# A change to a kernel

A Trainium2 kernel in Tile. Each change is traced through the code before it is run; then its result is given, and at the end why.

## The inputs

From the reference program:

~~~python
D_MODEL = 1024
BATCH = 1
SEQ = 2048
DEPTH = 1
N_META = 16
BLOCK = 128
PAD = BLOCK - N_META
HEAD_DIM = 64
SB_HEADS = 8
SB_WIDTH = SB_HEADS * HEAD_DIM
SWA_Q_HEADS = 16
SWA_KV_HEADS = 2
SWA_GROUP = SWA_Q_HEADS // SWA_KV_HEADS
SWA_WIDTH = SWA_Q_HEADS * HEAD_DIM
SWA_KV_WIDTH = SWA_KV_HEADS * HEAD_DIM
WINDOW = 128
ROPE_THETA = 10000.0
RMS_EPS = 1e-6
SPLITS = (SB_WIDTH, SB_WIDTH, SB_WIDTH, SWA_WIDTH, SWA_KV_WIDTH, SWA_KV_WIDTH, SB_WIDTH, SWA_WIDTH, D_MODEL, D_MODEL)
IN_COLS = sum(SPLITS)
kernel_name = "hybrid_stickbreak_swa_sink_gated"
_drawn_inputs = setup_inputs
def setup_inputs(seed: int = 0) -> dict:
    key = jax.random.key(seed)
    ks = jax.random.split(key, 10)
    f32 = jnp.float32
    x = jax.random.normal(ks[0], (BATCH, SEQ, D_MODEL), f32)
    meta_tokens = jax.random.normal(ks[1], (N_META, D_MODEL), f32)
    norm_gain = 1.0 + 0.02 * jax.random.normal(ks[2], (DEPTH, D_MODEL), f32)
    w_in = jax.random.normal(ks[3], (DEPTH, D_MODEL, IN_COLS), f32) * D_MODEL ** -0.5
    w_branch_sb = jax.random.normal(ks[4], (DEPTH, SB_WIDTH, D_MODEL), f32) * SB_WIDTH ** -0.5
    w_branch_swa = jax.random.normal(ks[5], (DEPTH, SWA_WIDTH, D_MODEL), f32) * SWA_WIDTH ** -0.5
    w_out = jax.random.normal(ks[6], (DEPTH, D_MODEL, D_MODEL), f32) * D_MODEL ** -0.5
    attn_sinks = jax.random.normal(ks[7], (DEPTH, SWA_Q_HEADS), f32)
    final_norm_gain = 1.0 + 0.02 * jax.random.normal(ks[8], (D_MODEL,), f32)
    return {"x": x, "meta_tokens": meta_tokens, "norm_gain": norm_gain, "w_in": w_in,
            "w_branch_sb": w_branch_sb, "w_branch_swa": w_branch_swa, "w_out": w_out,
            "attn_sinks": attn_sinks, "final_norm_gain": final_norm_gain}
def setup_inputs(seed=0):
    import zlib
    import numpy as np
    out = dict(_drawn_inputs(seed))
    spreads = {}
    factors = {'meta_tokens': 4.942, 'norm_gain': 8.0, 'attn_sinks': 8.0, 'final_norm_gain': 3.0}
    for name, (base, spread) in spreads.items():
        noise = np.random.default_rng([zlib.crc32(name.encode()), seed]).standard_normal(out[name].shape)
        drawn = base * np.exp(spread * noise) if base else spread * noise
        out[name] = __import__('jax').numpy.asarray(drawn.astype(out[name].dtype))
    for name, factor in factors.items():
        out[name] = (out[name] * factor).astype(out[name].dtype)
    return out
~~~

## The kernel

This version passes the check below.

~~~python
from contextlib import ExitStack
import concourse.bass as bass
import concourse.tile as tile
from concourse import mybir
from concourse._compat import with_exitstack
F32 = mybir.dt.float32
F32R = mybir.dt.float32r
I32 = mybir.dt.int32
AF = mybir.ActivationFunctionType
ALU = mybir.AluOpType
AX = mybir.AxisListType
PSUM = bass.MemoryType.PSUM
DRAM = bass.MemoryType.DRAM
P = 128
D = 1024
KT = D // P
SEQ = 2048
NM = 16
GT = 512
RW = GT + NM
NB = SEQ // P
EPS = 1e-6
LT = 5
XS = 4
QB = 4
MID = 3
XP = (3, 7)
HS = True
SR = 1.05
ULAG = 3
AB = 6
QW = 6.0
C_SBQ, C_SBK, C_SBV, C_SWQ, C_SWK, C_SWV, C_SBZ, C_SWZ, C_GSB, C_GSW = (
    0, 512, 1024, 1536, 2560, 2688, 2816, 3328, 4352, 5376)
def f32(ap):
    return ap.bitcast(F32)
@with_exitstack
def tile_kernel(ctx, tc, x, xt, meta, metat, gain, w_in, w_sb, w_sw, w_out, sinks, fgain,
                cost, sint, ident_c, sel_c, out):
    nc = tc.nc
    V, A, G, T = nc.vector, nc.scalar, nc.gpsimd, nc.tensor
    def DMA(dst, src):
        nc.sync.dma_start(*(t.bitcast(F32) if t.dtype == F32R else t for t in (dst, src)))
    ctx.enter_context(tc.manual_schedule(engines={mybir.EngineType.PE}))
    cp = ctx.enter_context(tc.tile_pool(name="const", bufs=1, side="left"))
    dp = ctx.enter_context(tc.tile_pool(name="dram", bufs=1, space=DRAM))
    pp = ctx.enter_context(tc.tile_pool(name="ps", bufs=1, space=PSUM))
    def ps(tag):
        return pp.tile([P, 512], F32, tag=tag, name="ps_" + tag, bufs={"g": 2, "z": 2, "zm": 1, "t": 2, "o": 1}[tag])
    A.preload_act_table_set("natural_log_exp_and_others")
    ident = cp.tile([P, P], F32, name="ident")
    DMA(ident, ident_c)
    gn = cp.tile([P, KT], F32, name="gn")
    DMA(gn, gain.rearrange("o (k p) -> p (o k)", p=P))
    sel = cp.tile([P, 2, P], I32, name="sel")
    skb = cp.tile([P, 16], F32, name="skb")
    def late_consts():
        for i in range(2):
            DMA(sel[:, i, :], sel_c)
        DMA(skb, sinks.to_broadcast([P, 16]))
    vm = cp.tile([P, 4, 2, P], F32R, name="vm")
    wm = [cp.tile([P, GT], F32R, name=f"wm{i}") for i in range(2)]
    vn = cp.tile([P, 4], F32, name="vn")
    vf = cp.tile([P, 16], F32, name="vf")
    mx = cp.tile([P, KT, 48], F32R, name="mx")
    for t in (vm, mx):
        V.memset(f32(t), 0.0)
    def dram(name, shape, dt=F32):
        return dp.tile(shape, dt, tag=name, name=name)
    qd = [[dram(f"qd{p}_{g}", [2, P, GT], F32R) for g in range(4)] for p in range(4)]
    kd = [[dram(f"kd{p}_{g}", [2, P, GT + (NM if g == 3 else 0)], F32R) for g in range(4)] for p in range(4)]
    vd = [[dram(f"vd{p}_{g}", [2, P, 4, P], F32R) for g in range(4)] for p in range(4)]
    zs = [[dram(f"zs{p}_{g}", [P, GT]) for g in range(4)] for p in range(4)]
    zw = [[dram(f"zw{p}_{g}", [P, GT]) for g in range(4)] for p in range(8)]
    gs = [[dram(f"gs{p}_{g}", [P, GT]) for g in range(4)] for p in range(8)]
    gw = [[dram(f"gw{p}_{g}", [P, GT]) for g in range(4)] for p in range(8)]
    od = [[dram(f"od{p}_{g}", [P, GT]) for g in range(4)] for p in range(4)]
    ow = [[dram(f"ow{p}_{g}", [P, GT]) for g in range(4)] for p in range(8)]
    ksv = dram("ksv", [P, 4, P], F32R)
    vsv = dram("vsv", [P, 2 * P], F32R)
    vsplit, hsplit = [False], [True]
    def split(h, l, src):
        if hsplit[0]:
            A.copy(h, src)
        else:
            G.tensor_scalar(h, src, 1.0, 1.0, op0=ALU.mult, op1=ALU.mult)
        (V if vsplit[0] else G).tensor_tensor(l, src, f32(h), op=ALU.subtract)
    def evac_split(h, l, acc, scale=1.0):
        A.activation(h, acc, AF.Copy, scale=scale)
        V.scalar_tensor_tensor(l, acc, scale, f32(h), op0=ALU.mult, op1=ALU.subtract)
    def rsqrt(r, ssq, pool):
        V.tensor_scalar(ssq, ssq, 1.0 / D, EPS, op0=ALU.mult, op1=ALU.add)
        A.activation(r, ssq, AF.Ln)
        A.activation(r, r, AF.Exp, scale=-0.5)
        t = pool.tile([P, 4], F32, tag="nwt", name="nwt", bufs=2)[:r.shape[0], :r.shape[1]]
        V.tensor_tensor(t, r, r, op=ALU.mult)
        V.tensor_tensor(t, t, ssq, op=ALU.mult)
        V.tensor_scalar(t, t, -0.5, 1.5, op0=ALU.mult, op1=ALU.add)
        V.tensor_tensor(r, r, t, op=ALU.mult)
    clock = [0.0]
    def weave(main, side, ratio, credit=0.0):
        for c in main:
            clock[0] += c
            credit = min(credit + c * ratio, 6.0)
            while credit > 0:
                n = next(side, None)
                if n is None:
                    credit = float("-inf")
                    break
                if n == 0:
                    credit = 0.0
                    break
                credit -= n
        return credit
    def chain(*gens):
        for g in gens:
            yield from g
    def drain(*gens):
        for _ in chain(*gens):
            pass
    wp = ctx.enter_context(tc.tile_pool(name="w", bufs=1, side="right"))
    kept = {}
    put_off, ready = [], {}
    def weights(c0, w=w_in):
        if c0 in ready:
            return ready.pop(c0)
        n = w.shape[2]
        wh, wl = (wp.tile([P, KT, P], F32R, tag=t, name=t, bufs=3)[:, :n, :] for t in ("wh", "wl"))
        key = w.name, c0
        if key in kept:
            for t, k in zip((wh, wl), kept.pop(key)):
                DMA(t, k)
            return wh, wl
        raw = wp.tile([P, KT, P], F32, tag="raw", name="raw", bufs=2)[:, :n, :]
        DMA(raw, w[c0 // P])
        split(wh, wl, raw)
        kept[key] = [dram(f"{t}_{w.name}_{c0}", [P, n, P], F32R) for t in "hl"]
        for t, k in zip((wh, wl), kept[key]):
            if put_off is None:
                DMA(k, t)
            else:
                put_off.append((k, t))
        return wh, wl
    cst = ExitStack()
    def rings():
        lp = cst.enter_context(tc.tile_pool(name="cl", bufs=1, side="left"))
        return lambda dt=F32R: lp.tile([P, GT], dt, tag="L", name="ringl", bufs=32)
    def gated(src, zz, k, g, ring, stg):
        a, b = stg(), stg()
        DMA(a, src[k][g])
        DMA(b, zz[k][g])
        V.tensor_tensor(a, a, b, op=ALU.mult)
        h, l = ring(), ring()
        A.copy(h, a)
        V.tensor_tensor(l, a, f32(h), op=ALU.subtract)
        return h, l
    def finish(ringl, osw, first):
        cp = cst.enter_context(tc.tile_pool(name="wb", bufs=1, side="right"))
        banks = iter(range(1 << 30))
        def bank():
            return ps("gzt"[next(banks) % 3])
        def ringr(dt=F32R):
            return cp.tile([P, GT], dt, tag="R", name="ringr", bufs=32)
        def small(tag, bufs):
            return cp.tile([P, GT], F32, tag=tag, name=tag, bufs=bufs)
        fg = cp.tile([P, D], F32, name="fg")
        DMA(fg, fgain.to_broadcast([P, D]))
        def project(acc, ws, ox):
            nk = len(ox)
            for k in range(nk):
                (wh, wl), (h, l) = ws, ox[k]
                T.matmul(acc, lhsT=wh[:, k, :], rhs=h, start=k == 0, stop=False)
                T.matmul(acc, lhsT=wh[:, k, :], rhs=l, start=False, stop=False)
                T.matmul(acc, lhsT=wl[:, k, :], rhs=h, start=False, stop=k == nk - 1)
        for half, groups in enumerate(halves):
            part, merged, wo = {}, {}, {}
            def out_weights(k, ch):
                raw = small("a", AB)
                DMA(raw, w_out[0, k * P:(k + 1) * P, ch * GT:(ch + 1) * GT])
                h, l = wo[k, ch] = ringr(), ringr()
                A.copy(h, raw)
                V.tensor_tensor(l, raw, f32(h), op=ALU.subtract)
            osw2 = {}
            ws_of = {}
            order = [(d, g) for ds in ([0, 1, 2], *([d] for d in range(3, 8))) for g in groups for d in ds]
            for d, g in order:
                if d == 4 and g == groups[0]:
                    osb = {(k, g): gated(od, zs, k, g, ringr, lambda: small("a", AB)) for g in groups for k in range(4)}
                if d not in ws_of:
                    ws_of[d] = first if half == d == 0 else weights(d * P, w_sw)
                ws = ws_of[d]
                acc = bank()
                project(acc, ws, [osw[k, g] for k in range(8)])
                gt = small("gt", 3)
                DMA(gt, gw[d][g])
                part[d, g] = ringr(F32)
                V.tensor_tensor(part[d, g], acc, gt, op=ALU.mult)
            for d in range(8):
                ws = weights(d * P, w_sb)
                for g in groups:
                    acc = bank()
                    project(acc, ws, [osb[k, g] for k in range(4)])
                    gt = small("gt", 3)
                    DMA(gt, gs[d][g])
                    V.tensor_tensor(gt, acc, gt, op=ALU.mult)
                    V.tensor_tensor(gt, gt, part[d, g], op=ALU.add)
                    mh, ml = merged[d, g] = ringl(), ringl()
                    A.copy(mh, gt)
                    V.tensor_tensor(ml, gt, f32(mh), op=ALU.subtract)
                out_weights(d, 0)
            for k in range(KT):
                out_weights(k, 1)
            for g in groups:
                for t0 in range(0, 4, 2):
                    res, ssq = {}, {}
                    for ch in range(2):
                        cs = slice(ch * GT, (ch + 1) * GT)
                        for t in (t0, t0 + 1):
                            row = g * GT + t * P
                            if ch == 0:
                                res[t] = cp.tile([P, D], F32, tag="xr", name="res", bufs=3)
                                DMA(res[t], x[row:row + P, :])
                            acc = bank()
                            ts = slice(t * P, (t + 1) * P)
                            for k in range(KT):
                                (mh, ml), (wh, wl) = merged[k, g], wo[k, ch]
                                T.matmul(acc, lhsT=mh[:, ts], rhs=wh, start=k == 0, stop=False)
                                T.matmul(acc, lhsT=mh[:, ts], rhs=wl, start=False, stop=False)
                                T.matmul(acc, lhsT=ml[:, ts], rhs=wh, start=False, stop=k == KT - 1)
                            r = res[t][:, cs]
                            V.tensor_tensor(r, acc, r, op=ALU.add)
                            sq = cp.tile([P, GT], mybir.dt.bfloat16, tag="a", name="sq", bufs=AB)
                            if ch == 0:
                                ssq[t] = cp.tile([P, 2], F32, tag="ssq", name="ssq2", bufs=4)
                            A.activation(sq, r, AF.Square, accum_out=ssq[t][:, ch:ch + 1])
                    for t in (t0, t0 + 1):
                        row = g * GT + t * P
                        V.tensor_tensor(ssq[t][:, 0:1], ssq[t][:, 0:1], ssq[t][:, 1:2], op=ALU.add)
                        rs = cp.tile([P, 1], F32, tag="rs", name="rs2", bufs=4)
                        rsqrt(rs, ssq[t][:, 0:1], cp)
                        for ch in range(2):
                            cs = slice(ch * GT, (ch + 1) * GT)
                            V.scalar_tensor_tensor(res[t][:, cs], res[t][:, cs], rs, fg[:, cs], op0=ALU.mult, op1=ALU.mult)
                            if (half, g, t) == (1, groups[1], 3):
                                DMA(out[row:row + P, cs], res[t][:, cs])
                        if (half, g, t) != (1, groups[1], 3):
                            DMA(out[row:row + P, :], res[t])
                if half == 0:
                    g2 = halves[1][g - groups[0]]
                    osw2.update({(k, g2): gated(ow, zw, k, g2, ringl, lambda: small("a", AB)) for k in range(8)})
            osw = osw2
    fst = ExitStack()
    xp = fst.enter_context(tc.tile_pool(name="x", bufs=1, side="right"))
    tp = fst.enter_context(tc.tile_pool(name="tmp", bufs=1, side="right"))
    xh, xl = {}, {}
    def tmp(dt=F32, rows=P):
        return tp.tile([rows, GT], dt, tag="tmp", name="tmp", bufs=7)
    def ring_x(dt=F32):
        return tp.tile([P, GT], dt, tag="xs", name="xs", bufs=XS)
    def sums():
        return tp.tile([P, 2, 4], F32, tag="ssq", name="ssq", bufs=2)
    def squares(src, rows, n):
        ssq = sums()
        for i in range(n):
            for f in range(2):
                t = ring_x()
                DMA(t[:rows], src[i * rows:(i + 1) * rows, f * GT:(f + 1) * GT])
                A.activation(t[:rows], t[:rows], AF.Square, accum_out=ssq[:rows, f, i:i + 1])
        return ssq
    def scales(ssq, rows, n):
        V.tensor_tensor(ssq[:rows, 0, :n], ssq[:rows, 0, :n], ssq[:rows, 1, :n], op=ALU.add)
        rs = tp.tile([P, 4], F32, tag="rs", name="rs", bufs=2)
        rsqrt(rs[:rows, :n], ssq[:rows, 0, :n], tp)
        return rs
    def spread(rs, rows, n):
        acc = ps("t")
        for i in range(n):
            T.transpose(acc[:, i * rows:(i + 1) * rows], rs[:rows, i:i + 1].to_broadcast([rows, P]), ident[:rows, :rows])
        return acc[:, :n * rows]
    def group_scales(g):
        return scales(squares(x[g * GT:(g + 1) * GT, :], P, 4), P, 4)
    def scale_rows(rs, rb=None):
        if rb is None:
            rb = tp.tile([P, GT], F32, tag="rb", name="rb", bufs=1)
        A.copy(rb, spread(rs, P, 4))
        return rb
    def x_tiles(key, n):
        xh[key] = xp.tile([P, KT, GT], F32R, tag=f"xh{n}", name="xh")
        xl[key] = xp.tile([P, KT, GT], F32R, tag=f"xl{n}", name="xl")
    def normal(g, k, t, rb):
        V.scalar_tensor_tensor(t, t, gn[:, k:k + 1], rb, op0=ALU.mult, op1=ALU.mult)
        A.copy(xh[g][:, k, :], t)
        yield
        V.tensor_tensor(xl[g][:, k, :], t, f32(xh[g][:, k, :]), op=ALU.subtract)
    def prep(g, rs):
        x_tiles(g, g % 2)
        rb = scale_rows(rs)
        for k in range(KT):
            t = ring_x()
            DMA(t, xt[g, k])
            drain(normal(g, k, t, rb))
    def prep_meta(rs):
        t = ring_x()[:, :KT * NM].rearrange("p (k t) -> p k t", k=KT)
        DMA(t, metat.rearrange("(k p) t -> p k t", p=P))
        rows = spread(rs, NM, 1)
        V.tensor_tensor(t, t, gn.unsqueeze(2).to_broadcast([P, KT, NM]), op=ALU.mult)
        V.tensor_tensor(t, t, rows.unsqueeze(1).to_broadcast([P, KT, NM]), op=ALU.mult)
        A.copy(mx[:, :, 0:NM], t)
        V.tensor_tensor(mx[:, :, 32:], t, f32(mx[:, :, 0:NM]), op=ALU.subtract)
    def gemm(acc, w, g, pm=None):
        wh, wl = w
        for k in range(KT):
            T.matmul(acc, lhsT=wh[:, k, :], rhs=xh[g][:, k, :], start=k == 0, stop=False)
            T.matmul(acc, lhsT=wh[:, k, :], rhs=xl[g][:, k, :], start=False, stop=False)
            T.matmul(acc, lhsT=wl[:, k, :], rhs=xh[g][:, k, :], start=False, stop=k == KT - 1)
            if k < KT - 1 or pm is not None:
                yield 0.65
        if pm is not None:
            gemm_meta(pm, w)
    def gemm_meta(pm, w):
        for k in range(KT):
            for t in w:
                T.matmul(pm[:48, :P], lhsT=mx[:, k, :], rhs=t[:, k, :], start=k == 0 and t is w[0],
                         stop=k == KT - 1 and t is w[1])
    def meta_sum(pm):
        t = tmp(rows=NM)[:, :P]
        A.copy(t, pm[32:48, :P])
        V.tensor_tensor(t, pm[0:NM, :P], t, op=ALU.add)
        return t
    def meta_cols(ms, bank="zm"):
        tr = ps(bank)
        T.transpose(tr[:, :NM], ms, ident[:NM, :NM])
        return tr[:, :NM]
    def col_tile(w, g, use, first=False):
        acc = ps("g")
        pm = ps("zm") if first else None
        yield from gemm(acc, w, g, pm)
        use(g, acc, None if pm is None else meta_sum(pm))
        yield 0.65
    def sb_k(p):
        def use(g, acc, ms):
            h, l = tmp(F32R), tmp(F32R)
            evac_split(h, l, acc)
            for i, t in enumerate((h, l)):
                DMA(kd[p][g][i][:, :GT], t)
            if ms is not None:
                def later():
                    mc = meta_cols(ms, "zm" if p != 1 else "t")
                    h, l = tmp(F32R)[:, :NM], tmp(F32R)[:, :NM]
                    A.copy(h, mc)
                    V.tensor_tensor(l, mc, f32(h), op=ALU.subtract)
                    for i, t in enumerate((h, l)):
                        DMA(kd[p][3][i][:, GT:], t)
                pending.append(later)
        return weights(C_SBK + p * P), use, True
    def sb_q(p):
        def use(g, acc, ms):
            h, l = tmp(F32R), tmp(F32R)
            evac_split(h, l, acc, 0.125)
            DMA(qd[p][g][0], h)
            DMA(qd[p][g][1], l)
        return weights(C_SBQ + p * P), use, False
    def to_rows(acc, hv, lv):
        t = tmp()
        A.copy(t, acc)
        def later():
            tr = ps("zm")
            for i in range(4):
                T.transpose(tr[:, i * P:(i + 1) * P], t[:, i * P:(i + 1) * P], ident)
            evac_split(hv, lv, tr.rearrange("p (b a d) -> p b a d", b=4, a=2))
        return later
    def meta_rows(ms, hv, lv):
        mv = ms.rearrange("p (a d) -> p a d", a=2)
        A.copy(hv, mv)
        V.tensor_tensor(lv, mv, f32(hv), op=ALU.subtract)
    pending, soon = [], []
    def flush(queue):
        todo = queue[:]
        del queue[:]
        for f in todo:
            f()
    def flush_all():
        while soon or pending:
            flush(soon)
            flush(pending)
    def sb_v(p):
        def use(g, acc, ms):
            t, d = tmp(), tmp()
            A.copy(t, acc)
            V.tensor_tensor(d[:, :GT - 1], t[:, 1:], acc[:, :GT - 1], op=ALU.subtract)
            f0 = p % 2 * 8
            A.copy(vf[:, f0 + g % 2 * 4:f0 + g % 2 * 4 + 4], t.rearrange("p (b q) -> p b q", b=4)[:, :, 0])
            def join(nxt):
                V.tensor_tensor(d[:, GT - 1:], nxt, t[:, GT - 1:], op=ALU.subtract)
                if g % 2 == 0:
                    A.copy(vn[:, p:p + 1], t[:, 0:1])
            def rows():
                tr = ps("zm")
                for i in range(4):
                    T.transpose(tr[:, i * P:(i + 1) * P], d[:, i * P:(i + 1) * P], ident)
                vt = tp.tile([P, 4, 2, P], F32R, tag="vt", name="vt", bufs=1)
                evac_split(vt[:, :, :, 0:64], vt[:, :, :, 64:128], tr.rearrange("p (b a d) -> p b a d", b=4, a=2))
                DMA(vd[p][g].rearrange("a p b d -> p b a d"), vt)
            def firsts():
                tr = ps("zm")
                T.transpose(tr[:8, :P], vf[:, f0:f0 + 8], ident)
                vb = tmp(F32R)[:8, :2 * P].rearrange("p (a d) -> p a d", a=2)
                meta_rows(tr[:8, :P], vb[:, :, 0:64], vb[:, :, 64:128])
                DMA(vm[64 + 4 * g:72 + 4 * g, p], vb)
            def meta():
                mc = meta_cols(ms)
                m = tmp()
                mv, md = m[:, :NM + 1], m[:, 32:32 + NM]
                G.memset(mv[:, NM:], 0.0)
                A.copy(mv[:, :NM], mc)
                V.tensor_tensor(md, mv[:, 1:], mv[:, :NM], op=ALU.subtract)
                join(mv[:, 0:1])
                def turned():
                    tr = ps("t")
                    T.transpose(tr[:NM, :P], md, ident)
                    meta_rows(tr[:NM, :P], vm[0:NM, p, :, 0:64], vm[0:NM, p, :, 64:128])
                    A.copy(vm[32:32 + NM, p], f32(vm[0:NM, p]))
                    rows()
                soon.append(turned)
            if ms is None:
                join(vn[:, p:p + 1] if g % 2 else vf[:, f0 + 4:f0 + 5])
            pending.append(rows if ms is None else meta)
            if g % 2 == 0:
                pending.append(lambda: soon.append(firsts))
        return weights(C_SBV + p * P), use, "back"
    def gate(c0, dst, silu):
        def use(g, acc, ms):
            e = tmp()
            A.activation(e, acc, AF.Sigmoid)
            if silu:
                V.tensor_tensor(e, acc, e, op=ALU.mult)
            DMA(dst[g], e)
        return weights(c0), use, False
    def tiles_by_tile(makes, groups, meta=False):
        for mk in makes:
            w, use, wants = mk()
            for n, g in enumerate(reversed(groups) if wants == "back" else groups):
                yield from lagged(col_tile(w, g, use, meta and wants and n == 0))
    def by_group(ts, groups, meta=False):
        for n, g in enumerate(groups):
            for w, use, wants in ts:
                yield from lagged(col_tile(w, g, use, meta and wants and n == 0))
    def lagged(gen):
        for n, c in enumerate(gen):
            yield c
            if n in (1, 6):
                flush(soon if n == 1 else pending)
    def window(half, groups, sp):
        kk = sp.tile([P, 4, 9 * P], F32R, name="kk")
        vv = sp.tile([P, 9, 2, P], F32R, name="vv")
        ct = sp.tile([P, 2 * GT], F32, name="ct")
        sn = sp.tile([P, 2 * GT], F32, name="sn")
        DMA(ct, cost[:, groups[0] * GT:(groups[0] + 2) * GT])
        DMA(sn, sint[:, groups[0] * GT:(groups[0] + 2) * GT])
        if half == 0:
            cm = sp.tile([P, NM], F32, name="cm")
            sm = sp.tile([P, NM], F32, name="sm")
            DMA(cm, cost[:, SEQ:])
            DMA(sm, sint[:, SEQ:])
            V.memset(f32(kk[:, :, 8 * P:]), 0.0)
            V.memset(f32(vv[:, 8]), 0.0)
        else:
            DMA(kk[:, :, 8 * P:], ksv)
            DMA(vv[:, 8].rearrange("p a d -> p (a d)"), vsv)
        def rope(acc, c, s, t, u, scale):
            for o in range(0, P, 64):
                A.activation(u[o:o + 32], acc[o + 32:o + 64], AF.Copy, scale=scale)
                A.activation(u[o + 32:o + 64], acc[o:o + 32], AF.Copy, scale=scale)
            V.scalar_tensor_tensor(t, acc, scale, c, op0=ALU.mult, op1=ALU.mult)
            V.tensor_tensor(u, u, s, op=ALU.mult)
            G.tensor_tensor(t, t, u, op=ALU.add)
        def put_k(t, c0, n):
            cs = slice(c0, c0 + n)
            for a in range(2):
                r = slice(64 * a, 64 * a + 64)
                o = slice(64 - 64 * a, 128 - 64 * a)
                for d in (r, o):
                    A.copy(kk[d, 2 * a, cs], t[r])
                for d in (r, o):
                    V.tensor_tensor(kk[d, 2 * a + 1, cs], t[r], f32(kk[r, 2 * a, cs]), op=ALU.subtract)
        def cols(n):
            return slice(n * GT, (n + 1) * GT)
        def sw_k():
            def use(g, acc, ms):
                n = g - groups[0]
                t = tmp()
                rope(acc, ct[:, cols(n)], sn[:, cols(n)], t, tmp(), 1.0)
                put_k(t, n * GT, GT)
                if ms is not None:
                    def later():
                        t, u = (tmp()[:, :NM] for _ in range(2))
                        rope(meta_cols(ms), cm, sm, t, u, 1.0)
                        put_k(t, 8 * P, NM)
                    pending.append(later)
            return weights(C_SWK), use, True
        def sw_v():
            def use(g, acc, ms):
                n = g - groups[0]
                rows = to_rows(acc, vv[:, 4 * n:4 * n + 4, :, 0:64], vv[:, 4 * n:4 * n + 4, :, 64:128])
                def later():
                    rows()
                    if ms is not None:
                        meta_rows(ms, vv[:NM, 8, :, 0:64], vv[:NM, 8, :, 64:128])
                    if half == 0 and n == 0:
                        DMA(ksv, kk[:, :, 0:P])
                        DMA(vsv, vv[:, 0].rearrange("p a d -> p (a d)"))
                pending.append(later)
            return weights(C_SWV), use, True
        qs = {}
        def sw_q(p):
            def use(g, acc, ms):
                n = g - groups[0]
                t = tmp()
                rope(acc, ct[:, cols(n)], sn[:, cols(n)], t, tmp(), 0.125)
                q = sp.tile([P, 2, GT], F32R, tag="q", name="q", bufs=QB)
                for a in range(2):
                    r = slice(64 * a, 64 * a + 64)
                    o = slice(64 - 64 * a, 128 - 64 * a)
                    A.copy(q[r, a, :], t[r])
                    V.tensor_tensor(q[o, a, :], t[r], f32(q[r, a, :]), op=ALU.subtract)
                qs[p, g] = q, clock[0] + QW
            return weights(C_SWQ + p * P), use, False
        def scores(s, g, i, st):
            kv = s // 2
            blk = 4 * (g - groups[0]) + i
            sc = sp.tile([P, 4, P + 1], F32, tag="sc", name="sc", bufs=4)
            edge = half == 0 and blk == 7
            if edge:
                G.memset(sc, -1e30)
            G.tensor_copy(sc[:, :, P], skb[:, 4 * s:4 * s + 4])
            for pr in range(2):
                acc = ps("z")
                av = acc.rearrange("p (a c k) -> p a c k", a=2, c=2)
                for a in range(2):
                    lq = qs[2 * s + pr, g][0][:, a, i * P:(i + 1) * P]
                    for hl in range(2):
                        T.matmul(acc[:, a * 256:(a + 1) * 256], lhsT=lq,
                                 rhs=kk[:, 2 * kv + hl, blk * P:(blk + 2) * P], start=hl == 0, stop=hl == 1)
                nk = NM if edge else P
                A.copy(sc[:, 2 * pr:2 * pr + 2, :nk], av[:, :, 1, :nk])
                V.copy_predicated(sc[:, 2 * pr:2 * pr + 2, :P], sel, av[:, :, 0, :])
            nm, den = (sp.tile([P, 4], F32, tag=t, name=t, bufs=2) for t in ("nm", "den"))
            V.tensor_reduce(nm, sc, op=ALU.max, axis=AX.X, negate=True)
            for hh in range(4):
                A.activation(sc[:, hh, :], sc[:, hh, :], AF.Exp, bias=nm[:, hh:hh + 1], accum_out=den[:, hh:hh + 1])
            V.reciprocal(den, den)
            V.tensor_tensor(sc[:, :, :P], sc[:, :, :P], den.unsqueeze(2).to_broadcast([P, 4, P]), op=ALU.mult)
            st["sc"] = sc
        dv = []
        def differences(b):
            w = tmp().rearrange("p (b a d) -> p b a d", b=2, a=2)
            V.tensor_tensor(w, f32(vv[:, b:b + 2]), f32(vv[:, b + 1:b + 3]), op=ALU.subtract)
            t = tmp()[:, :2 * P].rearrange("p (b a d) -> p b a d", b=2, a=2)
            V.tensor_tensor(t, w[:, :, :, 0:64], w[:, :, :, 64:], op=ALU.add)
            d = ring_x(F32R).rearrange("p (b a d) -> p b a d", b=2, a=2)
            A.copy(d[:, :, :, 0:64], t)
            V.tensor_tensor(d[:, :, :, 64:], t, f32(d[:, :, :, 0:64]), op=ALU.subtract)
            dv.extend([d[:, 0], d[:, 1]])
        def turn(s, g, i, st):
            tr = ps("t")
            for hh in range(4):
                T.transpose(tr[:, hh * P:(hh + 1) * P], st["sc"][:, hh, :P], ident)
            ph, pl, ch, cl = (sp.tile([P, 4, P], F32R, tag=t, name=t, bufs=1) for t in ("ph", "pl", "ch", "cl"))
            evac_split(ph, pl, tr.rearrange("p (a k) -> p a k", a=4))
            for full, cur in ((ph, ch), (pl, cl)):
                G.affine_select(out=cur, in_=f32(full), pattern=[[0, 4], [-1, P]],
                                compare_op=ALU.is_ge, fill=0.0, base=0, channel_multiplier=1)
            st["p"] = (ph, pl, ch, cl)
        def values(s, g, i, st):
            kv = s // 2
            blk = 4 * (g - groups[0]) + i
            if i == 0:
                os_[0] = sp.tile([P, 2, GT], F32, tag="os", name="os", bufs=1)
            o = ps("o")
            vc, vp = dv[blk][:, kv, :], vv[:, blk + 1, kv, :]
            ph, pl, ch, cl = (t.rearrange("p a k -> p (a k)") for t in st["p"])
            for j, (lv, rp) in enumerate(((vp, ph), (vp, pl), (vc, ch), (vc, cl))):
                T.matmul(o, lhsT=lv, rhs=rp, start=j == 0, stop=j == 3)
            t = tmp(rows=64)
            A.copy(t, o[64:128])
            ov = o[0:64].rearrange("p (b a q) -> p b a q", b=2, a=2)
            tv = t.rearrange("p (b a q) -> p b a q", b=2, a=2)
            for a in range(2):
                V.tensor_tensor(os_[0][64 * a:64 * a + 64, :, i * P:(i + 1) * P],
                                ov[:, :, a, :], tv[:, :, a, :], op=ALU.add)
            if i == 3:
                for pr in range(2):
                    DMA(ow[2 * s + pr][g], os_[0][:, pr, :])
        os_ = [None]
        ending = []
        def attend():
            units = [(s, g, i, {}) for s in range(4) for g in groups for i in range(4)]
            n = len(units)
            for u in range(n + ULAG):
                if u >= ULAG:
                    turn(*units[u - ULAG])
                yield 1.25
                if u < n:
                    last = 2 * units[u][0] + 1, units[u][1]
                    while last not in qs or (clock[0] < qs[last][1] and not ending):
                        yield 0
                    scores(*units[u])
                    if u < 4:
                        differences(2 * u)
                    yield 0.9
                if u >= ULAG:
                    values(*units[u - ULAG])
        return sw_k, sw_v, sw_q, attend, ending
    def stick(groups, bp):
        kt, vc = {}, {}
        rows_of = {}
        for g in groups:
            w = wm[g % 2]
            G.memset(f32(w), 1.0)
            G.affine_select(out=w, in_=f32(w), pattern=[[-1, 4], [0, P]], compare_op=ALU.is_equal, fill=0.0,
                            base=-64 - 4 * g, channel_multiplier=1)
        av_todo = []
        def load_kv(h, g):
            p, a = divmod(h, 2)
            r = slice(64 * a, 64 * a + 64)
            if h not in kt:
                kt[h] = bp.tile([P, (4 - groups[0]) * GT + NM], F32R, tag="k", name="kt", bufs=2)
            for c in range(g, 4):
                if (h, c) in vc:
                    continue
                c0 = (c - groups[0]) * GT
                cs = slice(c0, c0 + GT + (NM if c == 3 else 0))
                DMA(kt[h][0:64, cs], kd[p][c][0][r])
                DMA(kt[h][64:128, cs], kd[p][c][1][r])
                v = vc[h, c] = bp.tile([P, 4, P], F32R, tag="v", name="vc", bufs=5)
                DMA(v, vd[p][c][a])
        def load_q(h, g):
            p, a = divmod(h, 2)
            r = slice(64 * a, 64 * a + 64)
            q1 = bp.tile([P, GT], F32R, tag="q1", name="q1", bufs=2)
            q2 = bp.tile([P, GT], F32R, tag="q2", name="q2", bufs=2)
            for t in range(2):
                DMA(q1[64 * t:64 * t + 64], qd[p][g][t][r])
                DMA(q2[64 * t:64 * t + 64], qd[p][g][1 - t][r])
            return q1, q2
        state = {}
        def row(h, g, n, j):
            if n == j == 0:
                load_kv(h, g)
                state[h, g] = {"q": load_q(h, g), "last": {}}
            st = state[h, g]
            last = st["last"]
            b0 = 4 * (g + n) + j
            nb = min(4, NB - b0)
            end = b0 + nb == NB
            w = nb * P + (NM if end and nb < 4 else 0)
            k0 = (b0 - 4 * groups[0]) * P
            own = end and nb == 4
            z = ps("z")
            zm = ps("zm") if own else None
            for t, qt in enumerate(st["q"]):
                lq = qt[:, j * P:(j + 1) * P]
                T.matmul(z[:, :w], lhsT=lq, rhs=kt[h][:, k0:k0 + w], start=t == 0, stop=t == 1)
                if own:
                    T.matmul(zm[:, :NM], lhsT=lq, rhs=kt[h][:, k0 + w:k0 + w + NM], start=t == 0, stop=t == 1)
            r = bp.tile([P, RW], F32, tag="row", name="row", bufs=12)
            A.activation(r[:, :w], z[:, :w], AF.Sigmoid, scale=-1.0)
            if own:
                A.activation(r[:, w:w + NM], zm[:, :NM], AF.Sigmoid, scale=-1.0)
                w += NM
            if n == 0:
                G.affine_select(out=r[:, :P], in_=r[:, :P], pattern=[[1, P]], compare_op=ALU.is_ge,
                                fill=1.0, base=-1, channel_multiplier=-1)
            V.tensor_tensor_scan(r[:, :w], r[:, :w], r[:, :w], last[j] if n else 1.0, op0=ALU.mult, op1=ALU.min)
            last[j] = r[:, w - 1:w]
            rows_of[h, g, n, j] = r
        def turn(h, g, n, i):
            i = 3 - i if n == 0 else i
            nr = i + 1 if n == 0 else 4
            tr = ps("t")
            for j in range(nr):
                k0 = (i - j) % 4 * P
                T.transpose(tr[:, j * P:(j + 1) * P], rows_of[h, g, n - (j > i), j][:, k0:k0 + P], ident)
            m = nr * P
            wh = bp.tile([P, GT], F32R, tag="wh", name="wth", bufs=3)
            wl = bp.tile([P, GT], F32R, tag="wl", name="wtl", bufs=3)
            evac_split(wh[:, :m], wl[:, :m], tr[:, :m])
            av_todo.append((h, g, vc[h, g + n][:, i, :], wh[:, :m], wl[:, :m], n == 0 and i == 3, i == (0 if g == 3 else 3) and g + n == 3))
        def turn_meta(h, g):
            p, a = divmod(h, 2)
            tr = ps("zm")
            for j in range(4):
                T.transpose(tr[:NM, j * P:(j + 1) * P], rows_of[h, g, 3 - g, j][:, GT - P * j:GT - P * j + NM], ident)
            w = wm[g % 2]
            evac_split(w[0:NM], w[32:32 + NM], tr[:NM])
            av_todo.append((h, g, vm[:, p, a, :], w, None, False, False))
        def values():
            h, g, v, wh, wl, first, last = av_todo.pop(0)
            st = state[h, g]
            if first:
                st["o"] = ps("o")
            o = st["o"]
            n = wh.shape[1]
            for r in (wh, wl):
                if r is not None:
                    T.matmul(o[:, :n], lhsT=v, rhs=r, start=first and r is wh, stop=last and r is wl)
            if last:
                p, a = divmod(h, 2)
                t = tmp(rows=64)
                A.copy(t, o[64:128])
                V.tensor_tensor(t, o[0:64], t, op=ALU.add)
                DMA(od[p][g][64 * a:64 * a + 64], t)
            return 0.22 if wl is None else 0.43
        steps = [(h, g, n, j) for h in range(8) for g in reversed(groups) for n in range(4 - g) for j in range(4)]
        n = len(steps)
        turned = []
        for s in range(n + LT + 3):
            if s < n:
                row(*steps[s])
                yield 0.45
            t = s - LT
            if 0 <= t < n:
                if sum(steps[t][1:3]) == steps[t][3] == 3:
                    turn_meta(*steps[t][:2])
                    turned.append(s)
                    yield 0.43
                turn(*steps[t])
                turned.append(s)
                yield 0.43
            while av_todo and turned[0] < s - 1:
                del turned[0]
                yield values()
    sbt = [lambda p=p, f=f: f(p) for f, p in ((sb_k, 0), (sb_k, 1), (sb_q, 0), (sb_v, 0), (sb_v, 1), (sb_q, 1),
                                              (sb_k, 2), (sb_v, 2), (sb_q, 2), (sb_k, 3), (sb_v, 3), (sb_q, 3))]
    gts = ([lambda p=p: gate(C_SBZ + p * P, zs[p], True) for p in range(4)]
           + [lambda p=p: gate(C_SWZ + p * P, zw[p], True) for p in range(8)]
           + [lambda p=p: gate(C_GSB + p * P, gs[p], False) for p in range(8)]
           + [lambda p=p: gate(C_GSW + p * P, gw[p], False) for p in range(8)])
    halves = ([2, 3], [0, 1])
    g0, g1 = halves[0]
    with (tc.tile_pool(name="start", bufs=1, side="left") as bp,
          tc.manual_schedule(engines={mybir.EngineType.DVE, mybir.EngineType.Activation, mybir.EngineType.SP})):
        hsplit[0] = vsplit[0] = True
        raws, accs, ms = [], {}, [None] * 3
        def unscaled(g, k, t):
            DMA(t, xt[g, k])
            uh, ul = xh["u", g][:, k, :], xl["u", g][:, k, :]
            A.activation(uh, t, AF.Copy, scale=gn[:, k:k + 1])
            V.scalar_tensor_tensor(ul, t, gn[:, k:k + 1], f32(uh), op0=ALU.mult, op1=ALU.subtract)
        def wide(g, i):
            t = bp.tile([P, D], F32, tag="row0", name="row0", bufs=3)
            DMA(t, x[g * GT + i * P:g * GT + (i + 1) * P, :])
            return t
        def square(t, ssq, i):
            A.activation(t, t, AF.Square, accum_out=ssq[:, 0, i:i + 1])
        def products(g, n, tag):
            accs[g, n] = ps(tag)
            drain(gemm(accs[g, n], ts[n][0], ("u", g)))
        def meta_product(n):
            pm = ps("zm")
            gemm_meta(pm, ts[n][0])
            ms[n] = meta_sum(pm)
        def out_of(g, n, rb):
            t = tmp()
            V.tensor_tensor(t, accs[g, n], rb, op=ALU.mult)
            yield
            ts[n][1](g, t, ms[n] if g == g0 else None)
        def in_turns(*gens):
            live = list(gens)
            while live:
                live = [i for i in live if next(i, i) is not i]
        ts = [sbt[0]()]
        x_tiles(("u", g0), 1)
        for k in range(KT):
            raws.append(bp.tile([P, GT], F32, tag="raw0", name="raw0", bufs=KT))
            unscaled(g0, k, raws[k])
        ts.extend([sbt[2](), sbt[1]()])
        products(g0, 0, "g")
        products(g0, 1, "g")
        ssq0, ssq1 = sums(), sums()
        for t in (ssq0, ssq1):
            V.memset(t, 0.0)
        rows = [wide(g0, i) for i in range(3)]
        for i, t in enumerate(rows):
            square(t, ssq0, i)
        rows = [ring_x() for _ in range(2)]
        for f, t in enumerate(rows):
            DMA(t, x[g0 * GT + 3 * P:g0 * GT + 4 * P, f * GT:(f + 1) * GT])
        for f, t in enumerate(rows):
            A.activation(t, t, AF.Square, accum_out=ssq0[:, f, 3:4])
        rs = scales(ssq0, P, 4)
        products(g0, 2, "z")
        xh["u", g1] = bp.tile([P, KT, GT], F32R, tag="uh", name="uh")
        xl["u", g1] = bp.tile([P, KT, GT], F32R, tag="ul", name="ul")
        for k in range(KT):
            if k == 2:
                rb0 = scale_rows(rs, bp.tile([P, GT], F32, tag="rb0", name="rb0"))
            unscaled(g1, k, bp.tile([P, GT], F32, tag="raw1", name="raw1", bufs=4))
        rsm = scales(squares(meta, NM, 1), NM, 1)
        prep_meta(rsm)
        products(g1, 0, "z")
        x_tiles(g0, 0)
        rows = [wide(g1, i) for i in range(3)]
        for k in range(0, KT, 2):
            in_turns(*(normal(g0, j, raws[j], rb0) for j in (k, k + 1)))
            if 2 <= k < 5:
                square(rows[k // 2 - 1], ssq1, k // 2 - 1)
        square(rows[2], ssq1, 2)
        square(wide(g1, 3), ssq1, 3)
        meta_product(0)
        products(g1, 1, "o")
        meta_product(2)
        in_turns(*(out_of(g0, n, rb0) for n in range(2)))
        hsplit[0] = False
        ready[C_SWK] = weights(C_SWK)
        rs = scales(ssq1, P, 4)
        products(g1, 2, "t")
        rb1 = scale_rows(rs)
        ready[C_SWV] = weights(C_SWV)
        for k, t in put_off:
            DMA(k, t)
        x_tiles(g1, 1)
        new = [ring_x() for _ in range(4)]
        for k, t in enumerate(new):
            DMA(t, xt[g1, k])
        in_turns(out_of(g0, 2, rb0), normal(g1, 0, new[0], rb1))
        for k in range(1, KT):
            if k >= 4:
                new.append(ring_x())
                DMA(new[k], xt[g1, k])
        in_turns(*(normal(g1, j, new[j], rb1) for j in (1, 2)))
        in_turns(*(normal(g1, j, new[j], rb1) for j in (3, 4)))
        in_turns(*(normal(g1, j, new[j], rb1) for j in (5, 6, 7)))
    put_off = None
    for n in range(3):
        drain(out_of(g1, n, rb1))
    for half, groups in enumerate(halves):
        with tc.tile_pool(name=f"swa{half}", bufs=1, side="left") as sp:
            m = half == 0
            vsplit[0] = True
            if not m:
                ts = [mk() for mk in sbt[:3]]
                rs = rs1
            if not m:
                drain(by_group(ts[:2], groups[:1]))
                prep(groups[1], rs)
                drain(by_group(ts[2:], groups[:1]), by_group(ts, groups[1:]))
            if m:
                late_consts()
            sw_k, sw_v, sw_q, attend, ending = window(half, groups, sp)
            q = [[lambda p=p: sw_q(p) for p in (2 * s, 2 * s + 1)] for s in range(4)]
            steps = [(s, g) for s in range(4) for g in groups]
            if m:
                drain(by_group([sw_k(), sw_v()], groups, m))
            else:
                drain(tiles_by_tile([sw_k, sw_v], groups))
            drain(tiles_by_tile(q[0], groups[:1]), tiles_by_tile(sbt[3:4], groups, m))
            main = chain(*[chain(tiles_by_tile(q[s], [g]), tiles_by_tile(sbt[3 + j:4 + j], groups, m))
                           for j, (s, g) in enumerate(steps) if j], tiles_by_tile([sbt[11], *gts[:2]], groups, m))
            side = attend()
            weave(main, side, 4 * 2.15 / 20.8 * SR)
            ending.append(1)
            drain(side)
            flush_all()
        with tc.tile_pool(name=f"sb{half}", bufs=1, side="left") as bp:
            vsplit[0] = False
            side = stick(groups, bp)
            drain(tiles_by_tile(gts[2:3], groups))
            if half == 0:
                rs0, rs1 = (group_scales(g) for g in halves[1])
            n_mid = 22 if half == 0 else 20
            cost_sb = 8 * sum(4 * (4 - g) for g in groups) * 1.31 + 16 * 0.75
            weave(tiles_by_tile(gts[3:3 + n_mid], groups), side, cost_sb / (n_mid * 10.4))
            drain(side)
        if half == 0:
            ts = [mk() for mk in gts[3 + n_mid:]]
            drain(by_group(ts, groups[:1]), by_group(ts[:1], groups[1:]))
            prep(halves[1][0], rs0)
            drain(by_group(ts[1:], groups[1:]))
        else:
            ringl = rings()
            osw = {}
            todo = [(k, g) for k in range(8) for g in halves[0]]
            for mk in gts[3 + n_mid:]:
                if mk is gts[-1]:
                    with tc.manual_schedule(engines={mybir.EngineType.Activation}):
                        drain(tiles_by_tile([mk], groups))
                        A.preload_act_table_set("natural_log_exp_and_others")
                else:
                    drain(tiles_by_tile([mk], groups))
                for k, g in todo[:4]:
                    osw[k, g] = gated(ow, zw, k, g, ringl, tmp)
                del todo[:4]
            for k, g in todo:
                osw[k, g] = gated(ow, zw, k, g, ringl, tmp)
    first = weights(0, w_sw)
    fst.close()
    finish(ringl, osw, first)
    cst.close()
_OUT = (2048, 1024)
def kernel(**inputs):
    import numpy as np
    import concourse.bacc as bacc
    from concourse.bass_utils import run_bass_kernel_spmd
    a = {k: np.asarray(v) for k, v in inputs.items()}
    half = 32
    inv = np.power(10000.0, (-np.arange(half, dtype=np.float32) / np.float32(half)).astype(np.float64)).astype(np.float32)
    pos = np.arange(SEQ + NM - 1, -1, -1, dtype=np.float32)
    ang = (pos[None, :] * inv[:, None]).astype(np.float64)
    sin = np.sin(ang).astype(np.float32)
    q = np.arange(P)
    def col_tiles(w):
        return w.reshape(w.shape[0] // P, P, w.shape[1] // P, P).transpose(2, 1, 0, 3)
    arrays = {
        "x": a["x"][0, ::-1],
        "xt": a["x"][0, ::-1].reshape(4, GT, KT, P).transpose(0, 2, 3, 1),
        "meta": a["meta_tokens"][::-1],
        "metat": a["meta_tokens"][::-1].T,
        "gain": a["norm_gain"],
        "w_in": col_tiles(a["w_in"][0]),
        "w_sb": col_tiles(a["w_branch_sb"][0]),
        "w_sw": col_tiles(a["w_branch_swa"][0]),
        "w_out": a["w_out"],
        "sinks": a["attn_sinks"],
        "fgain": a["final_norm_gain"][None],
        "cost": np.tile(np.cos(ang).astype(np.float32), (4, 1)),
        "sint": np.tile(np.concatenate([-sin, sin]), (2, 1)),
        "ident": np.eye(P, dtype=np.float32),
        "sel": (q[None, :] >= q[:, None]).astype(np.int32),
    }
    arrays = {k: np.ascontiguousarray(v) for k, v in arrays.items()}
    nc = bacc.Bacc("TRN2", target_bir_lowering=False, num_devices=1)
    args = [nc.dram_tensor(f"in_{k}", v.shape, mybir.dt.from_np(v.dtype), kind="ExternalInput").ap()
            for k, v in arrays.items()]
    args.append(nc.dram_tensor("out_0", _OUT, F32, kind="ExternalOutput").ap())
    with tile.TileContext(nc, schedule_with_timeline_sim=True) as tc:
        tile_kernel(tc, *args)
    r = run_bass_kernel_spmd(nc, [{f"in_{k}": v for k, v in arrays.items()}], core_ids=[0])
    return np.ascontiguousarray(r.results[0]["out_0"].reshape(_OUT)[::-1])[None]
~~~

## The check

Each version is built for the chip and then run in the instruction-level simulator with its race detector on. The run must end, and the outputs must be finite and agree with the reference within bounds. A version can fail by a data race, a semaphore race, a deadlock, NaN or inf, wrong values, a read of memory that it has not written, or a refusal by the build. The simulator fills memory that was never written with NaN and refuses most reads of bytes that still belong to an earlier tile. Tile gives a tile its slot at its first write; tiles of one tag take their slots in the order in which the code first writes them, while other ready work may be reordered; a deadlock over slots is found when the kernel is built. The race detector takes semaphore waits and drains, with what follows from them, as order. Queue order serves between TensorE's matmuls and transposes, except in the row-tile case below; on another engine it does not order a compute instruction's write after an earlier compute instruction's read, whatever the distance. It also counts as data races, when nothing orders them, two engines on one PSUM bank and 32-partition quadrant, reads included; two matmuls from different row tiles of one tiling mode into one bank and quadrant; and two Pool instructions in which different Q7 cores both read or both write the same 16 partitions, the cores being counted from each operand's start partition. A wait on an engine's compute instruction covers its earlier compute instructions. Most reads of SBUF or PSUM bytes last written under another tensor's name are refused, padding included.

## Change 1, to the kernel above

~~~diff
--- before.py
+++ after.py
@@ -121,7 +121,11 @@
     wp = ctx.enter_context(tc.tile_pool(name="w", bufs=1, side="right"))
     kept = {}
     put_off, ready = [], {}
-    def weights(c0, w=w_in):
+    def load(c0, w=w_in):
+        raw = wp.tile([P, KT, P], F32, tag="raw", name="raw", bufs=2)[:, :w.shape[2], :]
+        DMA(raw, w[c0 // P])
+        return raw
+    def weights(c0, w=w_in, raw=None):
         if c0 in ready:
             return ready.pop(c0)
         n = w.shape[2]
@@ -131,8 +135,7 @@
             for t, k in zip((wh, wl), kept.pop(key)):
                 DMA(t, k)
             return wh, wl
-        raw = wp.tile([P, KT, P], F32, tag="raw", name="raw", bufs=2)[:, :n, :]
-        DMA(raw, w[c0 // P])
+        raw = load(c0, w) if raw is None else raw
         split(wh, wl, raw)
         kept[key] = [dram(f"{t}_{w.name}_{c0}", [P, n, P], F32R) for t in "hl"]
         for t, k in zip((wh, wl), kept[key]):
@@ -323,7 +326,7 @@
                 T.matmul(pm[:48, :P], lhsT=mx[:, k, :], rhs=t[:, k, :], start=k == 0 and t is w[0],
                          stop=k == KT - 1 and t is w[1])
     def meta_sum(pm):
-        t = tmp(rows=NM)[:, :P]
+        t = tp.tile([NM, P], F32, tag="ms", name="ms", bufs=2)
         A.copy(t, pm[32:48, :P])
         V.tensor_tensor(t, pm[0:NM, :P], t, op=ALU.add)
         return t
@@ -751,8 +754,8 @@
             t = bp.tile([P, D], F32, tag="row0", name="row0", bufs=3)
             DMA(t, x[g * GT + i * P:g * GT + (i + 1) * P, :])
             return t
-        def square(t, ssq, i):
-            A.activation(t, t, AF.Square, accum_out=ssq[:, 0, i:i + 1])
+        def square(t, ssq, i, f=0):
+            A.activation(t, t, AF.Square, accum_out=ssq[:, f, i:i + 1])
         def products(g, n, tag):
             accs[g, n] = ps(tag)
             drain(gemm(accs[g, n], ts[n][0], ("u", g)))
@@ -775,8 +778,10 @@
             raws.append(bp.tile([P, GT], F32, tag="raw0", name="raw0", bufs=KT))
             unscaled(g0, k, raws[k])
         ts.extend([sbt[2](), sbt[1]()])
+        rsm = scales(squares(meta, NM, 1), NM, 1)
         products(g0, 0, "g")
         products(g0, 1, "g")
+        prep_meta(rsm)
         ssq0, ssq1 = sums(), sums()
         for t in (ssq0, ssq1):
             V.memset(t, 0.0)
@@ -787,7 +792,7 @@
         for f, t in enumerate(rows):
             DMA(t, x[g0 * GT + 3 * P:g0 * GT + 4 * P, f * GT:(f + 1) * GT])
         for f, t in enumerate(rows):
-            A.activation(t, t, AF.Square, accum_out=ssq0[:, f, 3:4])
+            square(t, ssq0, 3, f)
         rs = scales(ssq0, P, 4)
         products(g0, 2, "z")
         xh["u", g1] = bp.tile([P, KT, GT], F32R, tag="uh", name="uh")
@@ -796,33 +801,37 @@
             if k == 2:
                 rb0 = scale_rows(rs, bp.tile([P, GT], F32, tag="rb0", name="rb0"))
             unscaled(g1, k, bp.tile([P, GT], F32, tag="raw1", name="raw1", bufs=4))
-        rsm = scales(squares(meta, NM, 1), NM, 1)
-        prep_meta(rsm)
         products(g1, 0, "z")
         x_tiles(g0, 0)
         rows = [wide(g1, i) for i in range(3)]
+        raw2 = [load(c) for c in (C_SWK, C_SWV)]
+        for k, t in put_off[:2]:
+            DMA(k, t)
         for k in range(0, KT, 2):
             in_turns(*(normal(g0, j, raws[j], rb0) for j in (k, k + 1)))
-            if 2 <= k < 5:
+            if k == 2:
+                meta_product(0)
+            if k:
                 square(rows[k // 2 - 1], ssq1, k // 2 - 1)
-        square(rows[2], ssq1, 2)
-        square(wide(g1, 3), ssq1, 3)
-        meta_product(0)
+        t = wide(g1, 3)
+        for k, t_ in put_off[2:]:
+            DMA(k, t_)
+        del put_off[:]
+        square(t, ssq1, 3)
         products(g1, 1, "o")
         meta_product(2)
+        hsplit[0] = False
+        ready.update({c: weights(c, raw=raw) for c, raw in zip((C_SWK, C_SWV), raw2)})
+        new = [ring_x() for _ in range(4)]
+        for k, t in enumerate(new):
+            DMA(t, xt[g1, k])
         in_turns(*(out_of(g0, n, rb0) for n in range(2)))
-        hsplit[0] = False
-        ready[C_SWK] = weights(C_SWK)
         rs = scales(ssq1, P, 4)
         products(g1, 2, "t")
         rb1 = scale_rows(rs)
-        ready[C_SWV] = weights(C_SWV)
         for k, t in put_off:
             DMA(k, t)
         x_tiles(g1, 1)
-        new = [ring_x() for _ in range(4)]
-        for k, t in enumerate(new):
-            DMA(t, xt[g1, k])
         in_turns(out_of(g0, 2, rb0), normal(g1, 0, new[0], rb1))
         for k in range(1, KT):
             if k >= 4:
~~~

### Trace

1. The hunks, in order.
- `load` is new: it allocates a `raw` tile (2 slots) and loads it. `weights` takes an optional `raw`.
- `meta_sum` moves from tag `tmp` (7 slots) to a new tag `ms`, [16,128] F32, 2 slots, in `tp`.
- `square` gains the column argument `f`.
- The meta scales move ahead of the first products, and `prep_meta` comes right after `products(g0, 1, "g")`. Touched: `ssq`, `rs`, `xs`, `nwt`, PSUM `t`, `mx`.
- `square(t, ssq0, 3, f)` replaces the inline activation.
- C_SWK and C_SWV raws are loaded early; `put_off` is written out in three parts; `meta_product(0)` moves into the loop at k=2 (PSUM `zm`).
- `rows[2]` is squared at k=6. Both ready weights and the four `new` loads move ahead of `out_of` and `scales(ssq1)`.

2. Raw slots. The allocations run ts0, ts1, ts2, SWK, SWV, which take slots 0,1,0,1,0. SWK needs ts1's split done and SWV needs ts2's. Both splits are written before `raw2 = ...`. No other `raw` comes before `weights(c, raw=raw)`, so the right bytes are read under the right name.

3. `put_off` bookkeeping. Three `weights` calls append six pairs: ts0 h/l, ts1 h/l, ts2 h/l. `[:2]` sends ts0's and `[2:]` sends the other four. `del put_off[:]` empties the list, and SWK and SWV then append four, which the remaining loop sends. Every `kept` copy is written once. Does a loop variable clobber the wide tile? The second loop uses `t_`, so `square(t, ssq1, 3)` still gets `wide(g1, 3)`. The first loop overwrites `k` and `t` where neither is live.

4. Do the wh/wl slots deadlock? There are three slots, held by ts0, ts1 and ts2. SWK takes ts0's, whose readers after its split are its products for g0 and g1, `meta_product(0)` and the `put_off[:2]` DMAs. SWV takes ts1's, whose last readers are `products(g1, 1, "o")` and two DMAs of `put_off[2:]`. All are written before `ready.update`. DVE runs in manual order, so its subtract for SWK stalls it, but none of those readers depends on a later DVE instruction. No cycle arises.

5. SP order up to that point is: wide(g1) 0..2, raw2, `put_off[:2]`, wide(g1,3), `put_off[2:]`, `new`. `row0` has 3 slots, and wide(g1,3) needs `rows[0]` squared, done at k=2 (`rows[k // 2 - 1]` = rows[0]). k=4 squares rows[1] and k=6 rows[2]. All four columns of ssq1[:,0] are written, and column f=1 stays zero from the memset.

6. `xs`, 4 slots. Two meta squares, one `prep_meta`, two half rows, then four `new`: every earlier tile's last reader is already written. Between the four `new` loads and `normal(g1, 0, ...)` there is no other `ring_x`; `scales` takes `rs` and `nwt`, `out_of` takes `tmp`. Later, new[4..7] wait for normals 0..3. SP waits there, but Activation and DVE can run those normals without a later SP transfer. That closes it.

7. `ssq`, 2 slots: meta, ssq0, ssq1. ssq1 reuses meta's slot, and its memset comes after `scales` has read meta. The memset covers the whole tile, so nothing stale is read. `rs` goes rsm, rs(ssq0), rs(ssq1); the third waits for the `prep_meta` transpose, already written. The meta reads stay in `[:16, :, :1]`, written by the two accumulations.

8. `mx` before `meta_product(0)`. `V.memset(f32(t), 0.0)` comes first, then `prep_meta` writes columns 0:16 and 32:48, and columns 16:32 stay zero. Tile's tracking orders the matmul after both writers.

9. PSUM. `g` holds accs (g0,0) and (g0,1); `z` holds (g0,2) and (g1,0); `o` holds (g1,1). `t` goes meta spread, rb0 spread, (g1,2), rb1 spread: the meta spread is freed by the DVE multiply, the rb0 one by `A.copy`. `zm` has one slot; meta_product(2) waits for both reads of the first `meta_sum`, which were written in the k=2 trip. In `meta_sum`, ScalarE reads pm[32:48] and DVE then reads pm[0:16] after it through `t`. No overlap in a bank and quadrant is left open.

10. `ms` lifetime: could a third be needed while two are held? ms[0] and ms[2] wait in `pending` closures past the start block. The first flush of `pending` is at n=6 of the first sw_k tile, before `gemm_meta` and its `meta_sum`. Both `meta_cols` transposes are therefore written before the third allocation. sw_k's sum is consumed during sw_v's tile, again before sw_v's own sum. sw_v's is read by `meta_rows` in the next tile. Each sb_v or sb_k sum is likewise read by the next tile's flush; `turned` uses `md`, not `ms`. Half 1 passes no meta. Two slots suffice.

11. Operands of `ms`. It starts at partition 0 with 16 rows; the transpose uses `ident[:NM, :NM]`, and `rearrange` on a tile is used elsewhere. ScalarE and DVE write it, and DVE has one PSUM input. Legal.

12. Space, per partition, 32-byte padding. Const: 512+32+1024+64+4096+4096+32+64+1536 = 11456. `w`: 24576+8192 = 32768. `x`: 65536. `tmp` pool: 14336+8192+64+64+64+2048+4096 = 28864, plus `ms` 2×512 = 29888. Base 139648.
- start: 16384+12288+32768+2048+8192 = 71680, total 211328.
- swa0: kk 18432, vv 9216, ct/sn 8192, cm/sm 128, q 16384, sc 4×2080 = 8320, nm/den 128, four P tiles 8192, os 4096 = 73088, total 212736.
- sb1: k 16512, v 10240, q1/q2 8192, row 25344, wh/wl 12288 = 72576, total 212224.
The Trainium skill's SBUF page puts the usable size at about 208 KiB, 224 less 16 of descriptor scratch, which is 212992. The largest total is 256 bytes below it. Whether the builder reserves small constants beyond that is not in the printed lines.

13. GpSimd: the `G.tensor_scalar` splits of SWK and SWV keep partition 0 as start for both operands, so each core touches its own partitions. Their values are the same as before; `hsplit` is still False before both.

14. Weighing. Data flow, slot order and lifetimes close. Certain faults: none found. The riskiest new access is the `ms` tile held through the start block, closed by the n=6 flush before `gemm_meta`. The remaining risk is the 1 KiB added to a nearly full SBUF, where 256 bytes remain by the sum. The forecast is a pass, with a build refusal for space as the alternative.

Verdict before the run: it passes the check (chance of passing: 80 in 100).

### Result

The version passed the check.

## Why change 1 passed

A near version deadlocked:

~~~text
DeadlockException: Deadlock detected!
Tile raw_1064 (needed by I-1065, InstDMACopy from kernel.py::43) is waiting for a slot of tag 'raw' (without tag= or offset=, a tile's tag is its name) of pool 'w' (bufs=2); all of that tag's slots are held by raw_662, raw_670.
Tile wh_660 (needed by I-664, InstTensorScalarPtr from kernel.py::86) is waiting for a slot of tag 'wh' (without tag= or offset=, a tile's tag is its name) of pool 'w' (bufs=3); all of that tag's slots are held by wh_304, wh_346, wh_354.
If the tiles on a line above must be live at the same time, raise bufs= for their tag or give some of them another tag.
[cut]
~~~

From that version to this one (the hunks that bear on the fault; 4 others are left out):

~~~diff
--- before.py
+++ after.py
@@ -797,9 +802,10 @@
                 rb0 = scale_rows(rs, bp.tile([P, GT], F32, tag="rb0", name="rb0"))
             unscaled(g1, k, bp.tile([P, GT], F32, tag="raw1", name="raw1", bufs=4))
-        rsm = scales(squares(meta, NM, 1), NM, 1)
-        prep_meta(rsm)
         products(g1, 0, "z")
         x_tiles(g0, 0)
         rows = [wide(g1, i) for i in range(3)]
+        raw2 = [load(c) for c in (C_SWK, C_SWV)]
+        for k, t in put_off[:2]:
+            DMA(k, t)
         for k in range(0, KT, 2):
             in_turns(*(normal(g0, j, raws[j], rb0) for j in (k, k + 1)))
@@ -808,9 +814,13 @@
             if k:
                 square(rows[k // 2 - 1], ssq1, k // 2 - 1)
-        square(wide(g1, 3), ssq1, 3)
+        t = wide(g1, 3)
+        for k, t_ in put_off[2:]:
+            DMA(k, t_)
+        del put_off[:]
+        square(t, ssq1, 3)
         products(g1, 1, "o")
         meta_product(2)
         hsplit[0] = False
-        ready.update({c: weights(c) for c in (C_SWK, C_SWV)})
+        ready.update({c: weights(c, raw=raw) for c, raw in zip((C_SWK, C_SWV), raw2)})
         new = [ring_x() for _ in range(4)]
         for k, t in enumerate(new):
~~~

The most fragile place is the early split of `C_SWK`: `ready.update(...)` now stands before `in_turns(*(out_of(g0, n, rb0) for n in range(2)))`. Its `wh` needs a fourth allocation in a tag of three slots, so it waits for the slot of `ts[0]`. The readers of that slot include the deferred copies in `put_off`.

In the near version those copies came only in the last `for k, t in put_off:` loop, after the `DMA` calls of `out_of`. SP and DVE are both in `manual_schedule`. The code then gives this cycle:
- the Pool split waits for the slot;
- the slot waits for a `put_off` copy on SP;
- SP waits at the stores of `out_of`;
- those need DVE results queued behind the subtract of `C_SWK`;
- that subtract waits for the Pool split.

The message prints the first link: `wh_660`, needed by I-664, with all slots held by `wh_304`, `wh_346`, `wh_354`. The rest is read from the code. `raw_662` and `raw_670` are likely the two unsplit raws, and `raw_1064` a consequence.

`for k, t in put_off[:2]:` and `for k, t_ in put_off[2:]:` put all six copies on SP before those stores, so the cycle cannot form. The deciding rule, from code and message, is that a slot frees only after its readers, and a manual queue keeps its order. The kernel before the change was safe because `out_of` preceded the split.

On a chip. No chip run of this version is shown, and a pass in the simulator leaves that open.

The trace in hindsight. The forecast was right. Step 4 decided it: it listed the `put_off` DMAs among the readers of the old `wh` slots and found that none of them needs a later DVE instruction; step 5 gave the matching SP order. Recounted, the slots in step 2, the six pairs in step 3 and the sums in step 12 (211328, 212736 and 212224 bytes against 212992) agree with the code.

Step 14 named the `ms` tile as the riskiest access, while the near version broke at the slots already closed in step 4. Step 12 left open what the builder reserves beyond the printed tiles; the pass settles that this version fits.

To carry over. When a split or load moves ahead of other work on manually ordered queues, list every reader of the slot it must reuse, deferred copies included. Then check that no such reader sits on its queue behind something that waits for the moved work.
